# A change to a kernel

A Trainium2 kernel in raw Bass. Each change is traced through the code before it is run; then its result is given, and at the end why.

## The inputs

From the reference program:

~~~python
D_MODEL = 1024
BATCH = 1
SEQ = 256
DEPTH = 1
HEAD_DIM = 64
BRANCH_WIDTH = D_MODEL // 2
N_BRANCHES = 4
N_HEADS = BRANCH_WIDTH // HEAD_DIM
SSM_HEADS = N_HEADS
SSM_GROUPS = 2
SSM_STATE = 128
SSM_CONV = 4
SSM_CHUNK = 256
SSM_BC = SSM_GROUPS * SSM_STATE
SSM_CONV_DIM = BRANCH_WIDTH + 2 * SSM_BC
MOBA_BLOCK = 256
MOBA_TOPK = 3
MOBA_Q_CHUNK = 64
FOX_Q_BLOCK = 128
SWA_WINDOW = 128
SWA_KV_HEADS = 2
REL_BUCKETS = 32
REL_MAX_EXACT = REL_BUCKETS // 2
REL_MAX_DISTANCE = 1024
N_BIAS_HEADS = 2 * N_HEADS
D_FF = 256 * math.ceil(8 * D_MODEL / 3 / 256)
NORM_EPS = 1e-6
SPLIT_SIZES = (
    BRANCH_WIDTH,
    SSM_CONV_DIM,
    SSM_HEADS,
    3 * BRANCH_WIDTH,
    3 * BRANCH_WIDTH,
    N_HEADS,
    BRANCH_WIDTH,
    2 * SWA_KV_HEADS * HEAD_DIM,
    N_BRANCHES * D_MODEL,
)
D_IN_PROJ = sum(SPLIT_SIZES)
SPLIT_POINTS = [int(v) for v in np.cumsum(SPLIT_SIZES)[:-1]]
CHUNK = 64
Q_BLOCK = 128
N_MIX_HEADS = D_MODEL // HEAD_DIM
RWKV_DECAY_LORA = 64
def setup_inputs(seed=0):
    out = dict(first_inputs(seed))
    for name, value in second_inputs(seed + 1).items():
        if name != "x":
            out[name + "_2"] = value
    return out
def setup_inputs(seed=0):
    import zlib
    import numpy as np
    out = dict(_drawn_inputs(seed))
    spreads = {}
    factors = {'conv_b': 3.3,
     'sinks': 2.795,
     'rwkv_w2_2': 6.622,
     'rwkv_a0_2': 4.159,
     'rwkv_k_k_2': 118.866,
     'rwkv_k_a_2': 3.15,
     'rwkv_gn_g_2': 15.496,
     'rwkv_gn_b_2': 39.949,
     'mla_q_norm_g_2': 8.0,
     'mla_kv_norm_g_2': 8.0,
     'mla_q_qk_g_2': 8.0,
     'mla_k_qk_g_2': 8.0,
     'gdn_o_norm_g_2': 13.124,
     'ln_ffn_g_2': 3.564,
     'rwkv_r_k_2': 4.069}
    for name, (base, spread) in spreads.items():
        noise = np.random.default_rng([zlib.crc32(name.encode()), seed]).standard_normal(out[name].shape)
        drawn = base * np.exp(spread * noise) if base else spread * noise
        out[name] = jnp.asarray(drawn.astype(out[name].dtype))
    for name, factor in factors.items():
        out[name] = (out[name] * factor).astype(out[name].dtype)
    return out
~~~

## The kernel

This version passes the check below. Parts that the changes do not touch are left out, as marked.

~~~python
from contextlib import ExitStack
import concourse.bass as bass
from concourse import mybir
F32 = mybir.dt.float32
F32R = mybir.dt.float32r
I32 = mybir.dt.int32
ALU = mybir.AluOpType
ACT = mybir.ActivationFunctionType
AX_X = mybir.AxisListType.X
P = 128
S = 256
TT = S // P
D = 1024
KD = D // P
HD = 64
# ... lines 16 to 23 left out
RH = 6
MH, QK, NOPE, ROPE = 4, 96, 64, 32
NM = 2 * RH
LEVELS = 7
# ... lines 28 to 59 left out
GATE_PIECES = [(i, j) for i in range(8) for j in range(4)]
BIAS_LOADS = [(0, 8, 0, 0), (8, 4, 0, 20), (12, 4, 4, 24)]
# ... lines 62 to 69 left out
def columns(table):
    at, out = 0, {}
# ... lines 72 to 91 left out
def ring(names, banks, start=0):
    return [(name, banks[(start + k) % len(banks)]) for k, name in enumerate(names)]
HIGH = [4, 5, 6, 7]
ALL8 = [4, 5, 6, 7, 0, 1, 2, 3]
FILLS = norm_fills(0) + [(("table",), 4)]
# ... lines 97 to 105 left out
HALVES = [(0, 1), (2, 3), (4, 5)]
MATS = [(kind, g) for kind in ("by_b", "by_k") for both in HALVES for g in both]
def matrix(c, h):
    n = c * 3 + h // 2
    return 4 * (n // 2) + 2 * (h % 2) + n % 2
# ... lines 111 to 117 stand in the diff
         ("gd", 3): [("gv_T", 0), ("gv_T", 1), ("gk_T",), ("gn_ss",)], ("gd", 4): [("gn_r", 0), ("gn_r", 1)]}
def inverse_fills(fam):
    out = []
    for lv in range(1, LEVELS):
# ... lines 122 to 131 stand in the diff
FILL_USES = []
_seen = [0] * 8
for _name, _b in FILLS:
    FILL_USES.append(_seen[_b])
    _seen[_b] += 1
def build(nc, x, weights, params, params2, consts, tables, rel_bias, norm_final, positions, table_dram, out):
    with ExitStack() as ctx:
# ... lines 139 to 141 left out
        def sem(name):
            if name not in sems:
                sems[name] = ctx.enter_context(nc.semaphore(name))
            return sems[name]
# ... lines 146 to 149 left out
        def over(name, place, at, shape):
            return nc.alloc_sbuf_tensor_at(name, [P] + shape, F32R, offset=places[place] + 4 * at)
# ... lines 152 to 155 left out
        HT = placed("HT", [P, KD, S])
# ... lines 157 to 167 left out
        negident = sb("negident", [P, P])
        one_minus_mu = sb("one_minus_mu", [P, 11])
        ARENA = placed("ARENA", [P, 26112])
        OVER_HT, OVER_HN = over("OVER_HT", "HT", 0, [KD, S]), over("OVER_HN", "HN", 0, [KD, S])
        FIRST_HIGH, FIRST_LOW = over("FIRST_HIGH", "BIAS", 0, [KD, S]), over("FIRST_LOW", "BIAS", KD * S, [KD, S])
# ... lines 173 to 181 left out
        def area(at, *shape):
            n = 1
            for v in shape:
                n *= v
            a = ARENA[:, at:at + n]
            if len(shape) == 2:
                a = a.rearrange("p (a b) -> p a b", a=shape[0])
            return a
        def prm(name, j=0, n=1):
            a = PCOL[name][0] + j
            return PRM[:, a:a + n]
        P2 = BIAS[:, :, :].rearrange("p a b -> p (a b)")
# ... lines 194 to 202 stand in the diff
        TBL = ARENA[:, 8192:8192 + NT]
        def tbl(name):
            a, b = TCOL[name]
            return TBL[:, a:b]
        ident = cst("ident")
# ... lines 208 to 232 left out
        A3, KK, GM, BON, GG, LW, G3, E3, T3 = [area(2816 + 768 * i, 3, S) for i in range(9)]
        GZ = area(9728, 12, S)
        GQ, GK, GV, GGT = [GZ[:, 3 * i:3 * i + 3, :] for i in range(4)]
        GKB = area(12800, 3, S)
        GKE, GQD, GKD = [area(13568 + 384 * i, 3, P) for i in range(3)]
        BTk, KTk, GKT = [HN[:, 0, 384 * i:384 * (i + 1)] if i < 2 else area(14720, 384) for i in range(3)]
# ... lines 239 to 253 stand in the diff
        RR = area(23552, 2, 384)
        SA = area(24320, 2, 384)
        ST = area(25088 + 0, 3, HD)
# ... lines 257 to 264 left out
        YT2 = HT
# ... lines 266 to 271 left out
        def fill_arrived(eng, name):
            eng.wait_ge(sem("fills_written"), FILL_AT[name] + 1)
            return bank_of(name)
        def fill_out(ins, name):
            ins.then_inc(sem(f"fill_out{FILLS[FILL_AT[name]][1]}"), 1)
        def wait_fill_out(eng, name):
            f = FILL_AT[name]
            eng.wait_ge(sem(f"fill_out{FILLS[f][1]}"), FILL_USES[f] + 1)
# ... lines 280 to 369 left out
        def _(pe):
# ... lines 371 to 377 left out
            def open_fill(name):
                f = state["fill"]
                assert FILLS[f][0] == name, (FILLS[f], name)
                b = FILLS[f][1]
                if FILL_USES[f]:
                    pe.wait_ge(sem(f"fill_out{b}"), FILL_USES[f])
                return BK[b]
# ... lines 385 to 390 left out
            def close_fill(ins):
                state["fill"] += 1
                ins.then_inc(sem("fills_written"), 1)
# ... lines 394 to 402 left out
            def chunk(kind, i, k, n):
                slot, turn = weight_slots(kind, i)
                pe.wait_ge(sem(f"weights_in{slot}"), 16 * turn)
# ... lines 406 to 430 left out
            def product3(o, left, right, first=True, last=True, at=0):
                n = len(left[0])
                for k in range(n):
                    wait_operand(at + k)
# ... lines 435 to 479 left out
            first = (FIRST_HIGH, FIRST_LOW)
# ... lines 481 to 518 left out
            def scores(u):
# ... lines 520 to 531 left out
                pb, t = HD * (h % 2), h // 2
                if br == 4:
                    q, k = QTm[0:QK, h, :], KTm[0:QK, h, :]
                elif br == 3:
                    pb, t = HD * (h // 4), h % 4
# ... lines 537 to 632 left out
            def down(kind, high, low, nk, ready, fills):
# ... lines 634 to 637 left out
                for c in range(nk // 2):
                    w = split_piece(kind, c // 2, c % 2)
                    for k in range(2):
                        t = 2 * c + k
                        ready(t)
                        for tt in range(TT):
                            for dc in range(2):
                                ins = product3(o[2 * tt + dc][:, :],
                                               [[part[:, t, tt * P:(tt + 1) * P]] for part in (high, low)],
                                               [[part[:, k, dc * 512:(dc + 1) * 512]] for part in w],
                                               first=(t == 0), last=(t == nk - 1))
# ... lines 649 to 691 left out
            def head_sums(names, src, ready, count):
                pe.wait_ge(sem(ready), count)
                for o, t, last in tile_slots(names):
                    ins = pe.matmul(o, prm2("blockones", 0, P), src[:, t, :], start=True, stop=True)
                    if last:
                        close_fill(ins)
# ... lines 698 to 764 left out
            def row_sums(o, src):
                for c in range(2):
                    for t in range(3):
                        ins = pe.matmul(o[32 * c:32 * c + 32, :], HEADS[:, 32 * t:32 * t + 32], src[:, t, c * P:(c + 1) * P],
                                        start=(t == 0), stop=(t == 2))
                return ins
# ... lines 771 to 776 left out
            pe.wait_ge(sem("rw_squares"), 1)
# ... lines 778 to 811 left out
            def place(h):
                return HD * (h % 2), h // 2
            def head_pairs(kind):
                for gs in HALVES:
                    banks = open_halves((kind, gs[0]), (kind, gs[1]))
                    yield [(o, n, *PLACES[2 * g + n]) for n in range(2) for o, g in zip(banks, gs)]
            for spots in head_pairs("by_b"):
                for o, n, m, c, h in spots:
                    pb, t = place(h)
                    pe.matmul(o[:, n * S:n * S + P], A3[pb:pb + HD, t, c * P:(c + 1) * P],
                              R3[pb:pb + HD, t, c * P:(c + 1) * P], start=True, stop=True)
                for q in range(2):
                    for o, n, m, c, h in spots:
                        pb, t = place(h)
# ... lines 826 to 830 left out
            both = ARENA[:, 2048:2048 + 2 * 1536].rearrange("p (q w) -> p q w", q=2)
            for spots in head_pairs("by_k"):
                for o, n, m, c, h in spots:
                    pb, t = place(h)
# ... lines 835 to 861 left out
            def outputs(names, parts, state_q, state):
                for o, t, last in tile_slots(names):
                    for c in range(2):
                        for n, (a, b) in enumerate(parts):
                            for h in (2 * t, 2 * t + 1):
                                pb = HD * (h % 2)
# ... lines 868 to 875 left out
            def carried(name, keys):
                banks = open_halves((name, 0), (name, 1))
                for h in range(RH):
                    pb, t = place(h)
# ... lines 880 to 883 left out
            def inner_products(gs):
                banks = open_halves(("gqk", gs[0]), ("gqk", gs[1]))
                for n in range(2):
                    for o, g in zip(banks, gs):
                        m, c, h = PLACES[2 * g + n]
                        pb, t = place(h)
# ... lines 890 to 903 left out
            def rwkv_between(lv):
# ... lines 905 to 915 left out
                    for o, t, last in tile_slots([("beta", 0), ("beta", 1)]):
# ... lines 917 to 919 left out
                else:
                    for name, a in ((("g_e",), 512 + P), (("g_k",), 768)):
                        o = open_fill(name)
                        for t in range(3):
# ... lines 924 to 929 stand in the diff
                    o = open_fill(("st",))
                    for h in range(RH):
                        pb, t = place(h)
                        cols = slice(h * HD, (h + 1) * HD)
                        so = o[pb:pb + HD, t * HD:(t + 1) * HD]
# ... lines 935 to 938 left out
                elif lv == 2:
                    wait_fill_out(pe, ("r1", 0))
                    wait_fill_out(pe, ("r1", 1))
                    solve(("sa", 1), "rw", RR, 1)
                    inner_products(HALVES[1])
# ... lines 944 to 950 stand in the diff
                    wait_fill_out(pe, ("st",))
                    carried("r1", lambda t: KK[:, t, P:S])
                elif lv == 2:
                    wait_fill_out(pe, ("sa", 1))
                    pe.wait_ge(sem("b_masked"), 1)
                    outputs([("y", 0), ("y", 1)], [(SA, MB), (VT, MK)], lambda t: R3[:, t, P:S], ST)
                elif lv == 3:
                    for c in range(2):
                        o = open_fill(("gv_T", c))
# ... lines 960 to 979 stand in the diff
                for lv in range(1, LEVELS - 1):
                    for g in range(3):
                        pe.wait_ge(sem("masked_by_pool"), 15 * turn + 3 * (lv - 1) + g + 1)
                        if lv == 1:
                            pe.wait_ge(sem("inverse_started"), 3 * turn + g + 1)
# ... lines 985 to 1005 stand in the diff
                for g in range(3):
                    wait_fill_out(pe, (fam, "p", LEVELS - 1, g))
                    pe.wait_ge(sem("turned_by_dve"), 15 * turn + 12 + g + 1)
                    o = open_fill((fam, "tt", LEVELS - 1, g))
                    for n in range(4):
                        ins = pe.matmul(o[0:HD, n * HD:(n + 1) * HD], PMC[HD:P, 4 * g + n, :], um[HD:P, 4 * g + n, :],
                                        start=True, stop=True)
                    close_fill(ins)
            def wait_inverse(fam):
# ... lines 1015 to 1034 stand in the diff
            inverse("gd", delta_between, delta_after)
            wait_inverse("gd")
            for name in (("gv_T", 0), ("gv_T", 1), ("gk_T",)):
                wait_fill_out(pe, name)
            solve(("du", 0), "gd", GVT, 0)
            for b in range(4):
                pe.wait_ge(sem(f"fill_out{b}"), sum(bank == b for _, bank in FILLS))
# ... lines 1042 to 1059 left out
            for h in range(RH):
                pb, t = place(h)
# ... lines 1062 to 1106 left out
        def _(act):
# ... lines 1108 to 1118 left out
            def norm_stats(m):
# ... lines 1120 to 1134 left out
                if m != 2:
                    act.wait_ge(sem("rstd_ready"), m + 1)
                    act.activation(HN[:, 1, :], X[:, 1, :], ACT.Copy, scale=RSTD[:, 1:2]).then_inc(sem("hn1_ready"), 1)
            def split_high(k):
# ... lines 1139 to 1141 left out
                slot, turn = weight_slots(kind, i)
                act.wait_ge(sem(f"weights_in{slot}"), 16 * turn)
                if k >= 2 and kind != "out2":
                    wait_piece_used(act, k - 2)
                act.activation(piece_parts(k)[0], piece_source(k), ACT.Copy).then_inc(sem("pieces_high"), 1)
# ... lines 1147 to 1164 left out
            def gate_high(p):
                if p >= len(GATE_PIECES):
                    return
                slot, turn = weight_slots("gate", GATE_PIECES[p][0])
                act.wait_ge(sem(f"weights_in{slot}"), 16 * turn)
# ... lines 1170 to 1172 left out
                act.activation(high, src, ACT.Copy).then_inc(sem("gate_high"), 1)
            def conv_tap(n, release=True):
                job, half, _ = conv_tile(n)
# ... lines 1176 to 1187 left out
                if half and release:
                    act.wait_ge(sem("conv_tap"), n + 1)
                    act.sem_inc(sem(f"job_out{JOB_AT[job] % 4}"), 1)
# ... lines 1191 to 1202 left out
            def take_fill(name, dst, n, scale=1.0, rows=P):
                o = fill_arrived(act, name)
                fill_out(act.activation(dst, o[0:rows, 0:n], ACT.Copy, scale=scale), name)
            def flat(t):
                return t.rearrange("p a b -> p (a b)")
# ... lines 1208 to 1256 left out
            def take_probs_T(u):
# ... lines 1258 to 1262 left out
                act.activation(PT_[:, u % 2, :], BK[6][:, 0:384], ACT.Copy).then_inc(sem("probsT_by_act"), 1)
# ... lines 1264 to 1359 left out
            rows, levels = prm2("pair_rows", 0, 384), prm2("levels", 0, LEVELS * P).rearrange("p (l w) -> p l w", l=LEVELS)
            act.activation(LATE_ROWS[0:32, :], rows[HD:HD + 32, :], ACT.Copy)
            act.activation(LATE_ROWS[32:HD, :], rows[0:32, :], ACT.Copy)
            act.activation(levels[HD:P, 0:5, 0:HD], levels[HD:P, 0:5, HD:P], ACT.Copy).then_inc(sem("selectors_by_act"), 1)
# ... lines 1364 to 1366 left out
            act.activation(EALOG[0:RH, :], prm2("g_alog")[0:RH, :], ACT.Exp).then_inc(sem("a_ready"), 1)
# ... lines 1368 to 1386 left out
            act.activation(E3[:, :, :], E3[:, :, :], ACT.Exp).then_inc(sem("decay_exp"), 1)
# ... lines 1388 to 1417 left out
            act.activation(E3[:, :, :], GM[:, :, :], ACT.Exp, scale=-1.0).then_inc(sem("decay_exp"), 1)
# ... lines 1419 to 1432 left out
            take_fill(("b_T",), BTk, 384)
            take_fill(("k_T",), KTk, 384)
            for c in range(2):
                take_fill(("v_T", c), VT[:, c, :], 384)
# ... lines 1437 to 1452 stand in the diff
                    o = fill_arrived(act, (fam, "p", LEVELS - 1, g))
                    fill_out(act.activation(flat(PMC[HD:P, 4 * g:4 * g + 4, :]), o[HD:P, 0:256], ACT.Copy),
                             (fam, "p", LEVELS - 1, g))
                act.wait_ge(sem("turned_by_dve"), 15 * turn + 15)
                act.activation(VD[fam][HD:P, :, :], UM[fam][HD:P, :, :], ACT.Copy).then_inc(sem("halves_by_act"), 1)
                for g in range(3):
                    o = fill_arrived(act, (fam, "tt", LEVELS - 1, g))
                    fill_out(act.activation(flat(VD[fam][0:HD, 4 * g:4 * g + 4, :]), o[0:HD, 0:256], ACT.Copy, scale=-1.0),
                             (fam, "tt", LEVELS - 1, g))
            def rwkv_between(lv):
                if lv == 1:
                    for c in range(2):
                        take_fill(("av", c), RR[:, c, :], 384, -1.0)
                elif lv == 5:
                    for g in range(3):
# ... lines 1468 to 1473 stand in the diff
                elif lv == 4:
# ... lines 1475 to 1483 stand in the diff
                    row_roots(("gn_ss",), NROWS, P, 1.0 / HD, 1)
                elif lv == 5:
                    act.wait_ge(sem("y2_ready"), 1)
                    act.activation(OVER_HN[:, 0:3, :], YT2[:, 0:3, :], ACT.Copy).then_inc(sem("y2_high"), 1)
# ... lines 1488 to 1500 left out
            for t in range(3):
                act.wait_ge(sem("y2_ready"), 2 + t)
                act.activation(OVER_HN[:, 5 + t, :], YT2[:, 5 + t, :], ACT.Copy).then_inc(sem("y2_high"), 1)
# ... lines 1504 to 1525 left out
        def _(dve):
            steps = [0]
            def link(ins):
                steps[0] += 1
                ins.then_inc(sem("dve_steps"), 1)
                dve.wait_ge(sem("dve_steps"), steps[0])
            def bc(ap, shape):
                return ap.to_broadcast(shape)
            def flat(t):
                return t.rearrange("p a b -> p (a b)")
# ... lines 1536 to 1582 left out
            def conv_taps(n):
                job, half, _ = conv_tile(n)
# ... lines 1585 to 1633 left out
            dve.sem_inc(sem("params_halved"), 1)
# ... lines 1635 to 1665 left out
            def gate_low(p):
# ... lines 1667 to 1670 left out
                dve.tensor_tensor(low, src, high.bitcast(F32), ALU.subtract).then_inc(sem("gate_split"), 1)
# ... lines 1672 to 1791 left out
            for c in range(FF1_CHUNKS):
# ... lines 1793 to 1803 left out
                dve.sem_inc(sem(f"job_out{JOB_AT['ffn1', c, 1] % 4}"), 1)
# ... lines 1805 to 1844 left out
            def squares(m, dst, name):
                dve.tensor_tensor(dst[:, :, :], m[:, :, :], m[:, :, :], ALU.mult).then_inc(sem(name), 1)
            def means(names, dst, scale, eps, done):
# ... lines 1848 to 1852 left out
                dve.sem_inc(sem(done), 1)
# ... lines 1854 to 1864 left out
            dve.sem_inc(sem("latent_means"), 1)
# ... lines 1866 to 1885 left out
            dve.tensor_tensor(E3[:, :, :], GM[:, :, :], LW[:, :, :], ALU.subtract).then_inc(sem("decay_sums"), 1)
# ... lines 1887 to 1925 left out
            dve.sem_inc(sem("mla_qk_ready"), 1)
# ... lines 1927 to 1932 left out
            dve.sem_inc(sem("beta_in"), 1)
# ... lines 1934 to 1973 left out
            ins.then_inc(sem("rw_squares"), 1)
# ... lines 1975 to 1980 left out
            dve.tensor_tensor(KK[:, :, :], KK[:, :, :], E3[:, :, :], ALU.mult).then_inc(sem("alpha_ready"), 1)
# ... lines 1982 to 1988 left out
            dve.tensor_tensor(A3[:, :, :], A3[:, :, :], E3[:, :, :], ALU.mult).then_inc(sem("rw_factors"), 1)
# ... lines 1990 to 1996 left out
            job_out(dve.scalar_tensor_tensor(out=flat(GGT[:, 1:3, :]), in0=flat(GGT[:, 1:3, :]), scalar=1.0,
                                             in1=job_bank(("in2", 6, 1))[:, :], op0=ALU.add, op1=ALU.mult),
# ... lines 1999 to 2021 stand in the diff
                if lv < LEVELS - 2:
                    dve.transpose(flat(um), flat(tm)).then_inc(sem("turned_by_dve"), 1)
                else:
                    dve.transpose(um[0:32, :, 32:HD], tm[32:HD, :, 0:32])
                    dve.transpose(um[HD:96, :, 32:HD], tm[96:P, :, 0:32]).then_inc(sem("turned_by_dve"), 1)
# ... lines 2027 to 2032 stand in the diff
                        after(lv)
                part(LEVELS - 1)
                dve.wait_ge(sem("halves_by_act"), 1 if fam == "rw" else 2)
                for g in range(3):
                    fill_arrived(dve, (fam, "tt", LEVELS - 1, g))
                    dve.memset(UM[fam][HD:P, 4 * g:4 * g + 4, :], 0.0).then_inc(sem("halves_zeroed"), 1)
            def rwkv_between(lv):
# ... lines 2040 to 2070 left out
                elif lv == 6:
                    o = fill_arrived(dve, ("g_e",))[:, 0:384].rearrange("p (t w) -> p t w", t=3)
                    dve.tensor_tensor(GKE[:, :, :], o, GKB[:, :, P:S], ALU.mult)
# ... lines 2074 to 2079 stand in the diff
                    r = rhs[:, 1, :].rearrange("p (t q w) -> p q t w", q=2, w=HD)[:, par]
# ... lines 2081 to 2086 stand in the diff
                    fill_out(dve.tensor_tensor(m, o, m, ALU.mult), ("gqk", g))
            def delta_between(lv):
                if lv == 1:
# ... lines 2090 to 2094 left out
                    fill_out(ins, ("st",))
                    inner_products(HALVES[0])
                elif lv == 2:
                    inner_products(HALVES[1])
# ... lines 2099 to 2115 stand in the diff
                        .then_inc(sem("y2_split"), 1)
            def delta_after(lv):
                if lv == 1:
                    wait_fill_out(dve, ("av", 1))
                    subtract_state("r1", RR)
                elif lv == 4:
# ... lines 2122 to 2131 stand in the diff
                        .then_inc(sem("y2_split"), 1)
            for g in range(3):
                dve.wait_ge(sem("strict_by_act"), 2 * g + 2)
                start_inverse("rw", g)
            for g in range(6):
                o = fill_arrived(dve, ("by_k", g))[:, :].rearrange("p (n q w) -> p n q w", n=2, q=2)
                for q, dst, mask in ((1, SK, "strict"), (0, MK, "incl")):
                    ins = dve.tensor_tensor(dst[:, 2 * g:2 * g + 2, :], o[:, :, q, :],
# ... lines 2140 to 2156 stand in the diff
            fill_out(dve.tensor_copy(flat(ST), o[:, 0:3 * HD]), ("gst",))
            wait_fill_out(dve, ("gv_T", 1))
            subtract_state("gr1", GVT)
# ... lines 2160 to 2175 left out
            for name, tiles in ((("o_r", 0), (0, 1)), (("o_r", 1), (2,))):
                o = fill_arrived(dve, name)
                for n, t in enumerate(tiles):
                    ins = dve.tensor_tensor(YT2[:, 5 + t, :], GKB[:, t, :], o[:, n * S:(n + 1) * S], ALU.mult)
                    ins.then_inc(sem("y2_ready"), 1)
                    if t:
                        last_low(t - 1)
                dve.wait_ge(sem("y2_ready"), 2 + tiles[-1])
                dve.sem_inc(sem(f"fill_out{FILLS[FILL_AT[name]][1]}"), 1)
# ... lines 2185 to 2206 left out
        def _(pool):
            wait_fill_out(pool, ("table",))
            pool.dma_start(table_dram, PT_[0:2 * NH, 0, :].unsqueeze(1).to_broadcast([2 * NH, P, 384])).then_inc(sem("table_stored"), 16)
            pool.wait_ge(sem("table_stored"), 16)
            def load_bias(n):
                row, heads, at, used = BIAS_LOADS[n]
# ... lines 2213 to 2216 left out
                pool.dma_start(HEAD_BIAS[:, at:at + heads, :], diagonal).then_inc(sem(f"bias_in{n}"), 16)
# ... lines 2218 to 2261 left out
            pool.wait_ge(sem("rw_squares"), 2)
            pool.wait_ge(sem("decay_exp"), 3)
            pool.tensor_tensor(K3[:, :, :], K3[:, :, :], E3[:, :, :], ALU.mult)
# ... lines 2265 to 2285 stand in the diff
    from concourse.bass_utils import run_bass_kernel_spmd as run
    a = {k: np.asarray(v) for k, v in inputs.items()}
    f32 = np.float32
# ... lines 2289 to 2301 left out
    r, k, v, zw_za, zg, lat, gd = np.split(w2, np.cumsum([384, 384, 384, 128, 128, 416]), axis=1)
    rw = np.concatenate([zw_za, zg, k, v, r], axis=1)
# ... lines 2304 to 2322 left out
    def rows(v, at=0):
# ... lines 2324 to 2333 left out
    levels = []
    for lv in range(LEVELS):
# ... lines 2336 to 2363 left out
    after = np.where(key >= t, 0.0, NEG)
# ... lines 2365 to 2384 left out
~~~

## The check

Each version is built for the chip and then run in the instruction-level simulator with its race detector on. The run must end, and the outputs must be finite and agree with the reference within bounds. A version can fail by a data race, a semaphore race, a deadlock, NaN or inf, wrong values, a read of memory that it has not written, or a refusal by the build. The simulator fills memory that was never written with NaN and refuses most reads of bytes that still belong to an earlier tile.

## Change 1, to the kernel above

~~~diff
--- before.py
+++ after.py
@@ -111,7 +111,7 @@
 PLACES = sorted((matrix(c, h), c, h) for c in range(2) for h in range(RH))
 BETWEEN = {("rw", 1): [("av", 0), ("av", 1)], ("rw", 2): [("gq_r", 0), ("gq_r", 1)], ("rw", 3): [("gk_r", 0), ("gk_r", 1)],
            ("rw", 4): [("decay", g) for g in range(3)], ("rw", 5): [("beta", 0), ("beta", 1)],
-           ("rw", 6): [("g_e",), ("g_k",)],
+           ("rw", 6): [("g_e",), ("g_k",)] + [("gkk", g) for both in HALVES for g in both],
            ("gd", 1): [("st",), ("gqk", 0), ("gqk", 1)], ("gd", 2): [("sa", 1), ("gqk", 2), ("gqk", 3)],
            ("gd", 3): [("gn_mean", 0), ("gn_mean", 1), ("gqk", 4), ("gqk", 5)]}
 AFTER = {("gd", 1): [("r1", 0), ("r1", 1)], ("gd", 2): [("y", 0), ("y", 1)],
@@ -122,10 +122,9 @@
         out += [(fam, "p", lv, g) for g in range(3)] + BETWEEN.get((fam, lv), [])
         out += [(fam, "t" if lv < LEVELS - 1 else "tt", lv, g) for g in range(3)] + AFTER.get((fam, lv), [])
     return out
-GKK = [("gkk", g) for both in HALVES for g in both]
 POST = [("du", 0), ("gst",), ("gr1", 0), ("gr1", 1), ("du", 1), ("o", 0), ("o", 1), ("o_ss",),
         ("o_r", 0), ("o_r", 1)]
-FILLS += ring(MATS + inverse_fills("rw") + GKK + [("sa", 0)] + inverse_fills("gd"), ALL8)
+FILLS += ring(MATS + inverse_fills("rw") + [("sa", 0)] + inverse_fills("gd"), ALL8)
 FILLS += ring(POST, HIGH)
 FILLS += norm_fills(3) + [(("down2", b), 4 + b) for b in range(4)]
 FILL_AT = {name: k for k, (name, _) in enumerate(FILLS)}
@@ -194,9 +193,9 @@
         def prm2(name, j=0, n=1):
             a = P2COL[name][0] + j
             return P2[:, a:a + n]
-        def level_mask(lv):
+        def level_mask(lv, n=4):
             at = (0, P + HD, 2 * P + HD, 3 * P + HD, 4 * P + HD, 6 * P)[lv]
-            return prm2("levels", at, HD).unsqueeze(1).to_broadcast([P, 4, HD])
+            return prm2("levels", at, HD).unsqueeze(1).to_broadcast([P, n, HD])
         def cst(name):
             a, b = CCOL[name]
             return CST[:, a:b]
@@ -239,15 +238,17 @@
         VT = HN[:, 1, 0:768].rearrange("p (c w) -> p c w", c=2)
         GVT = area(15104, 2, 384)
         GSQ = [GKB, area(13568, 3, S)]
-        ATC = area(15872, NM, P)
+        STRICT = {"rw": area(15872, NM, P), "gd": area(8192, NM, P)}
+        CORNERS = area(15104, NM, HD)
+        YE, YQ = area(15872, 3, S), area(16640, 3, S)
         TMC, UMR, PMC, AN0, AN1, VDR = [area(17408 + 768 * i, NM, HD) for i in range(6)]
-        ANEG = [AN0, AN1]
+        AIN = [AN0, AN1]
         UMG, VDG = area(2816, NM, HD), area(25280, NM, HD)
         UM, VD = {"rw": UMR, "gd": UMG}, {"rw": VDR, "gd": VDG}
         MB = area(22016, NM, P)
         MK, SK = area(2816 + 768 * 5, NM, P), area(8192, NM, P)
         GAT = area(0, NM, P)
-        EYE, EYES = over("EYE", "ARENA", 1536, [P]), over("EYES", "ARENA", 1536 + P, [256])
+        EYES = area(1536, HD)
         GROWS = HN[0:HD, 0, 768:1024]
         KROWS, NROWS = HN[0:HD, 1, 768:896], HN[0:HD, 1, 896:1024]
         LATE_ROWS, HEADS = NF[:, 512:896], NF[:, 896:992]
@@ -924,6 +925,17 @@
                             ins = pe.matmul(o[:, t * P:(t + 1) * P], pair_rows(t), SM8[0:RH, a:a + P],
                                             start=True, stop=True)
                         close_fill(ins)
+                    wait_fill_out(pe, ("beta", 1))
+                    for spots in head_pairs("gkk"):
+                        for q in range(2):
+                            for o, n, m, c, h in spots:
+                                pb, t = place(h)
+                                a = c * P + q * HD
+                                ins = pe.matmul(o[q * HD:(q + 1) * HD, n * P:(n + 1) * P - q * HD],
+                                                GK[pb:pb + HD, t, a:a + HD], GKB[pb:pb + HD, t, a:(c + 1) * P],
+                                                start=True, stop=True)
+                                if q == 1 and n == 1:
+                                    close_fill(ins)
             def delta_between(lv):
                 if lv == 1:
                     wait_fill_out(pe, ("sa", 0))
@@ -944,7 +956,7 @@
                 elif lv == 3:
                     wait_fill_out(pe, ("y", 0))
                     wait_fill_out(pe, ("y", 1))
-                    head_sums([("gn_mean", 0), ("gn_mean", 1)], E3, "rw_squares", 2)
+                    head_sums([("gn_mean", 0), ("gn_mean", 1)], YE, "rw_squares", 2)
                     inner_products(HALVES[2])
             def delta_after(lv):
                 if lv == 1:
@@ -960,20 +972,21 @@
                         for t in range(3):
                             ins = pe.transpose(o[:, t * P:(t + 1) * P], GV[:, t, c * P:(c + 1) * P], ident)
                         close_fill(ins)
+                    wait_fill_out(pe, ("g_k",))
                     o = open_fill(("gk_T",))
                     for t in range(3):
                         ins = pe.transpose(o[:, t * P:(t + 1) * P], GKD[:, t, :], ident)
                     close_fill(ins)
                     pe.wait_ge(sem("rw_squares"), 3)
-                    close_fill(row_sums(open_fill(("gn_ss",))[:, 0:P], T3))
+                    close_fill(row_sums(open_fill(("gn_ss",))[:, 0:P], YQ))
                 elif lv == 4:
                     pe.wait_ge(sem("norm_rows"), 3)
                     spread_rows([("gn_r", 0), ("gn_r", 1)], NROWS)
-            def block_products(o, g, left, right, first):
+            def block_products(o, g, left, right):
                 for n in range(4):
                     for b in (0, HD):
                         ins = pe.matmul(o[b:b + HD, n * HD:(n + 1) * HD], left[b:b + HD, 4 * g + n, :],
-                                        right[b:b + HD, 4 * g + n, :], start=first, stop=(first or n == 3))
+                                        right[b:b + HD, 4 * g + n, :], start=True, stop=True)
                 return ins
             def inverse(fam, part, after=None):
                 um, vd, turn = UM[fam], VD[fam], 0 if fam == "rw" else 1
@@ -985,21 +998,20 @@
                         else:
                             wait_fill_out(pe, (fam, "t", lv - 1, g))
                         o = open_fill((fam, "p", lv, g))
-                        pe.matmul(o[:, 0:256], EYE[:, :], EYES[:, :], start=True, stop=False)
-                        close_fill(block_products(o, g, ANEG[lv % 2], TMC, False))
+                        close_fill(block_products(o, g, AIN[lv % 2], TMC))
                     part(lv)
                     for g in range(3):
                         wait_fill_out(pe, (fam, "p", lv, g))
                         if lv > 1:
                             pe.wait_ge(sem("turned_by_dve"), 15 * turn + 3 * (lv - 2) + g + 1)
-                        close_fill(block_products(open_fill((fam, "t", lv, g)), g, um, PMC, True))
+                        close_fill(block_products(open_fill((fam, "t", lv, g)), g, um, PMC))
                     if after:
                         after(lv)
                 for g in range(3):
                     wait_fill_out(pe, (fam, "t", LEVELS - 2, g))
                     o = open_fill((fam, "p", LEVELS - 1, g))
                     for n in range(4):
-                        ins = pe.matmul(o[HD:P, n * HD:(n + 1) * HD], ATC[0:HD, 4 * g + n, HD:P], TMC[0:HD, 4 * g + n, :],
+                        ins = pe.matmul(o[HD:P, n * HD:(n + 1) * HD], STRICT[fam][0:HD, 4 * g + n, HD:P], TMC[0:HD, 4 * g + n, :],
                                         start=True, stop=True)
                     close_fill(ins)
                 part(LEVELS - 1)
@@ -1015,20 +1027,8 @@
                 for g in range(3):
                     wait_fill_out(pe, (fam, "tt", LEVELS - 1, g))
                 pe.wait_ge(sem("halves_zeroed"), 3 if fam == "rw" else 6)
-            pe.wait_ge(sem("eyes_ready"), 1)
             inverse("rw", rwkv_between)
             wait_inverse("rw")
-            wait_fill_out(pe, ("beta", 1))
-            wait_fill_out(pe, ("g_k",))
-            for spots in head_pairs("gkk"):
-                for q in range(2):
-                    for o, n, m, c, h in spots:
-                        pb, t = place(h)
-                        a = c * P + q * HD
-                        ins = pe.matmul(o[q * HD:(q + 1) * HD, n * P:(n + 1) * P - q * HD], GK[pb:pb + HD, t, a:a + HD],
-                                        GKB[pb:pb + HD, t, a:(c + 1) * P], start=True, stop=True)
-                        if q == 1 and n == 1:
-                            close_fill(ins)
             for c in range(2):
                 wait_fill_out(pe, ("av", c))
             solve(("sa", 0), "rw", RR, 0)
@@ -1437,16 +1437,14 @@
             take_fill(("yM_T",), flat(YT2[:, 3:5, :]), 512)
             for g in range(6):
                 o = fill_arrived(act, ("by_b", g))[:, :].rearrange("p (n q w) -> p n q w", n=2, q=2)
-                act.activation(ATC[:, 2 * g:2 * g + 2, :], o[:, :, 1, :], ACT.Copy).then_inc(sem("strict_by_act"), 1)
+                act.activation(STRICT["rw"][:, 2 * g:2 * g + 2, :], o[:, :, 1, :], ACT.Copy).then_inc(sem("strict_by_act"), 1)
                 fill_out(act.activation(MB[:, 2 * g:2 * g + 2, :], o[:, :, 0, :], ACT.Copy), ("by_b", g))
             def inverse(fam, part, after=None):
                 turn = 0 if fam == "rw" else 1
                 for lv in range(1, LEVELS - 1):
                     for g in range(3):
-                        take_fill((fam, "p", lv, g), flat(PMC[:, 4 * g:4 * g + 4, :]), 256, -1.0)
+                        take_fill((fam, "p", lv, g), flat(PMC[:, 4 * g:4 * g + 4, :]), 256)
                     part(lv)
-                    for g in range(3):
-                        take_fill((fam, "t", lv, g), flat(TMC[:, 4 * g:4 * g + 4, :]), 256)
                     if after:
                         after(lv)
                 for g in range(3):
@@ -1468,6 +1466,16 @@
                         wait_fill_out(act, ("decay", g))
                         m = GAT[:, 4 * g:4 * g + 4, :]
                         act.activation(m, m, ACT.Exp).then_inc(sem("gdn_decay_exp"), 1)
+                    act.wait_ge(sem("gdn_decay_exp"), 3)
+                    for q in range(2):
+                        half = slice(q * HD, (q + 1) * HD)
+                        ins = act.activation(CORNERS[half], GAT[half, :, half], ACT.Copy)
+                    ins.then_inc(sem("corners_by_act"), 1)
+                elif lv == 6:
+                    for n in range(6):
+                        o = fill_arrived(act, ("gkk", n))
+                        ins = act.activation(flat(STRICT["gd"][:, 2 * n:2 * n + 2, :]), o[:, 0:2 * P], ACT.Copy)
+                        fill_out(ins, ("gkk", n))
             def delta_between(lv):
                 if lv == 2:
                     take_fill(("sa", 1), SA[:, 1, :], 384)
@@ -1475,9 +1483,10 @@
                     act.activation(OVER_HN[:, 3:5, :], YT2[:, 3:5, :], ACT.Copy).then_inc(sem("y2_high"), 1)
             def delta_after(lv):
                 if lv == 2:
-                    take_fill(("y", 0), flat(E3[:, 0:2, :]), 512)
-                    take_fill(("y", 1), E3[:, 2, :], S)
+                    take_fill(("y", 0), flat(YE[:, 0:2, :]), 512)
+                    take_fill(("y", 1), YE[:, 2, :], S)
                 elif lv == 3:
+                    act.wait_ge(sem("decayed_by_pool"), 4)
                     for c in range(2):
                         take_fill(("gv_T", c), GVT[:, c, :], 384)
                     take_fill(("gk_T",), GKT, 384)
@@ -1999,23 +2008,26 @@
                     ("in2", 6, 1))
             wait_fill_out(dve, ("g_ss",))
             dve.reciprocal(GROWS, GROWS).then_inc(sem("norm_rows"), 1)
-            eyes = EYES[:, :].rearrange("p (n w) -> p n w", n=4)
+            eyes = bc(EYES.unsqueeze(1), [P, 4, HD])
             dve.wait_ge(sem("selectors_by_act"), 1)
             at = prm2("levels", P, 4 * P).rearrange("p (l w) -> p l w", l=4)
             dve.transpose(at[:, :, HD:P], at[:, :, 0:HD]).then_inc(sem("masks_turned"), 1)
             fill_arrived(dve, ("v_T", 1))
-            dve.tensor_copy(EYE[:, :], ident)
             for q in range(2):
                 half = slice(q * HD, (q + 1) * HD)
-                ins = dve.tensor_copy(eyes[half], bc(negident[half, half].unsqueeze(1), [HD, 4, HD]))
+                ins = dve.tensor_copy(EYES[half], negident[half, half])
             link(ins)
-            dve.sem_inc(sem("eyes_ready"), 1)
             def start_inverse(fam, g):
                 um, tm = UM[fam][:, 4 * g:4 * g + 4, :], TMC[:, 4 * g:4 * g + 4, :]
-                link(dve.tensor_tensor(um, ATC[:, 4 * g:4 * g + 4, 0:HD], level_mask(0), ALU.mult))
-                link(dve.scalar_tensor_tensor(out=um, in0=um, scalar=-1.0, in1=eyes.bitcast(F32), op0=ALU.mult,
+                at = STRICT[fam][:, 4 * g:4 * g + 4, 0:HD]
+                link(dve.tensor_tensor(um, at, level_mask(0) if fam == "rw" else um, ALU.mult))
+                link(dve.scalar_tensor_tensor(out=um, in0=um, scalar=-1.0, in1=eyes, op0=ALU.mult,
                                               op1=ALU.subtract))
                 dve.transpose(flat(tm), flat(um)).then_inc(sem("inverse_started"), 1)
+            def update(fam, lv, g):
+                tm = flat(TMC[:, 4 * g:4 * g + 4, :])
+                o = fill_arrived(dve, (fam, "t", lv, g))
+                fill_out(dve.tensor_tensor(tm, tm, o[:, 0:256], ALU.subtract), (fam, "t", lv, g))
             def turn(fam, lv, g):
                 um, tm = UM[fam][:, 4 * g:4 * g + 4, :], TMC[:, 4 * g:4 * g + 4, :]
                 wait_fill_out(dve, (fam, "t", lv, g))
@@ -2027,6 +2039,8 @@
             def inverse(fam, part, after=None):
                 for lv in range(1, LEVELS - 1):
                     part(lv)
+                    for g in range(3):
+                        update(fam, lv, g)
                     for g in range(3):
                         turn(fam, lv, g)
                     if after:
@@ -2074,6 +2088,10 @@
                     fill_out(dve.tensor_tensor(GQD[:, :, :], o, GQ[:, :, P:S], ALU.mult), ("g_e",))
                     o = fill_arrived(dve, ("g_k",))[:, 0:384].rearrange("p (t w) -> p t w", t=3)
                     fill_out(dve.tensor_tensor(GKD[:, :, :], o, GK[:, :, 0:P], ALU.mult), ("g_k",))
+                    dve.wait_ge(sem("first_masks_by_pool"), 2)
+                    for g in range(3):
+                        wait_fill_out(dve, ("gkk", 2 * g + 1))
+                        start_inverse("gd", g)
             def subtract_state(name, rhs):
                 for par in range(2):
                     o = fill_arrived(dve, (name, par))
@@ -2081,6 +2099,7 @@
                     src = o[:, 0:3 * HD].rearrange("p (t w) -> p t w", t=3)
                     fill_out(dve.tensor_tensor(r, r, src, ALU.subtract), (name, par))
             def inner_products(gs):
+                dve.wait_ge(sem("decayed_by_pool"), 1)
                 for g in gs:
                     m = GAT[:, 2 * g:2 * g + 2, :]
                     o = fill_arrived(dve, ("gqk", g))[:, 0:2 * P].rearrange("p (n w) -> p n w", n=2)
@@ -2099,17 +2118,17 @@
                 elif lv == 3:
                     for name, a, b in ((("gn_mean", 0), 0, 2), (("gn_mean", 1), 2, 3)):
                         o = fill_arrived(dve, name)
-                        e = flat(E3[:, a:b, :])
+                        e = flat(YE[:, a:b, :])
                         fill_out(dve.scalar_tensor_tensor(out=e, in0=o[:, 0:(b - a) * S], scalar=-1.0 / HD, in1=e,
                                                           op0=ALU.mult, op1=ALU.add), name)
                         wait_fill_out(dve, name)
-                    squares(E3, T3, "rw_squares")
+                    squares(YE, YQ, "rw_squares")
                     inner_products(HALVES[2])
                 elif lv == 4:
                     wait_fill_out(dve, ("gn_ss",))
                     dve.reciprocal(NROWS, NROWS).then_inc(sem("norm_rows"), 1)
                     for t in range(3):
-                        dve.scalar_tensor_tensor(out=E3[:, t, :], in0=E3[:, t, :], scalar=prm2("gn_g", t),
+                        dve.scalar_tensor_tensor(out=YE[:, t, :], in0=YE[:, t, :], scalar=prm2("gn_g", t),
                                                  in1=GG[:, t, :], op0=ALU.mult, op1=ALU.mult)
                     dve.wait_ge(sem("y2_high"), 1)
                     dve.tensor_tensor(OVER_HT[:, 3:5, :], YT2[:, 3:5, :], OVER_HN[:, 3:5, :].bitcast(F32), ALU.subtract)\
@@ -2122,10 +2141,10 @@
                     dve.wait_ge(sem("y2_split"), 1)
                     for name, a, b in ((("gn_r", 0), 0, 2), (("gn_r", 1), 2, 3)):
                         o = fill_arrived(dve, name)
-                        e = flat(E3[:, a:b, :])
+                        e = flat(YE[:, a:b, :])
                         fill_out(dve.tensor_tensor(e, e, o[:, 0:(b - a) * S], ALU.mult), name)
                         wait_fill_out(dve, name)
-                    dve.tensor_tensor(YT2[:, 0:3, :], E3[:, :, :], BON[:, :, :], ALU.add).then_inc(sem("y2_ready"), 1)
+                    dve.tensor_tensor(YT2[:, 0:3, :], YE[:, :, :], BON[:, :, :], ALU.add).then_inc(sem("y2_ready"), 1)
                 elif lv == 5:
                     dve.wait_ge(sem("y2_high"), 2)
                     dve.tensor_tensor(OVER_HT[:, 0:3, :], YT2[:, 0:3, :], OVER_HN[:, 0:3, :].bitcast(F32), ALU.subtract)\
@@ -2140,17 +2159,6 @@
                                             bc(prm2(mask, 0, P).unsqueeze(1), [P, 2, P]), ALU.mult)
                 fill_out(ins, ("by_k", g))
             inverse("rw", rwkv_between)
-            for n in range(6):
-                o = fill_arrived(dve, ("gkk", n))[:, 0:2 * P].rearrange("p (n w) -> p n w", n=2)
-                dve.wait_ge(sem("gdn_decay_exp"), n // 2 + 1)
-                at, decay = ATC[:, 2 * n:2 * n + 2, :], GAT[:, 2 * n:2 * n + 2, :]
-                dve.tensor_tensor(at[0:HD, :, :], o[0:HD, :, :], decay[0:HD, :, :], ALU.mult)
-                ins = dve.tensor_tensor(at[HD:P, :, 0:HD], o[HD:P, :, 0:HD], decay[HD:P, :, HD:P], ALU.mult)
-                fill_out(ins, ("gkk", n))
-                if n % 2:
-                    wait_fill_out(dve, ("gkk", n))
-                    dve.sem_inc(sem("strict_by_dve"), 1)
-                    start_inverse("gd", n // 2)
             inverse("gd", delta_between, delta_after)
             split_low(PIECE_AT["out2", 0, 0])
             o = fill_arrived(dve, ("gst",))
@@ -2265,21 +2273,43 @@
             pool.tensor_tensor(R3[:, :, :], R3[:, :, :], GM[:, :, :], ALU.mult).then_inc(sem("factors_by_pool"), 1)
             pool.wait_ge(sem("factors_by_pool"), 1)
             pool.wait_ge(sem("masks_turned"), 1)
-            for fam, strict, turn in (("rw", "strict_by_act", 0), ("gd", "strict_by_dve", 1)):
-                for lv in range(1, LEVELS - 1):
-                    for g in range(3):
-                        pool.wait_ge(sem(strict), (g + 1) * (1 if turn else 2))
-                        if lv > 2:
-                            fill_arrived(pool, (fam, "p", lv - 2, g))
-                        elif turn:
-                            fill_arrived(pool, ("rw", "p", (5, 4)[lv - 1], g))
-                        pool.tensor_tensor(ANEG[lv % 2][:, 4 * g:4 * g + 4, :], ATC[:, 4 * g:4 * g + 4, 0:HD],
-                                           level_mask(lv), ALU.mult).then_inc(sem("masked_by_pool"), 1)
-                if turn == 0:
-                    for g in range(6):
-                        wait_fill_out(pool, ("by_b", g))
-                    pool.tensor_tensor(MB[:, :, :], MB[:, :, :], prm2("incl", 0, P).unsqueeze(1).to_broadcast([P, NM, P]),
-                                       ALU.mult).then_inc(sem("b_masked"), 1)
+            def masks(fam, lv):
+                for g in range(3):
+                    if lv > 2:
+                        fill_arrived(pool, (fam, "p", lv - 2, g))
+                    elif fam == "gd":
+                        fill_arrived(pool, ("rw", "p", 4, g))
+                    pool.tensor_tensor(AIN[lv % 2][:, 4 * g:4 * g + 4, :], STRICT[fam][:, 4 * g:4 * g + 4, 0:HD],
+                                       level_mask(lv), ALU.mult).then_inc(sem("masked_by_pool"), 1)
+            pool.wait_ge(sem("strict_by_act"), 6)
+            for lv in range(1, LEVELS - 1):
+                masks("rw", lv)
+            for g in range(6):
+                wait_fill_out(pool, ("by_b", g))
+            pool.tensor_tensor(MB[:, :, :], MB[:, :, :], prm2("incl", 0, P).unsqueeze(1).to_broadcast([P, NM, P]),
+                               ALU.mult).then_inc(sem("b_masked"), 1)
+            pool.wait_ge(sem("corners_by_act"), 1)
+            for lv, first in enumerate((UMG, VDG)):
+                pool.tensor_tensor(first[:, :, :], CORNERS[:, :, :], level_mask(lv, NM), ALU.mult)\
+                    .then_inc(sem("first_masks_by_pool"), 1)
+            pool.wait_ge(sem("first_masks_by_pool"), 2)
+            strict = STRICT["gd"]
+            for g in range(3):
+                fill_arrived(pool, ("rw", "p", 5, g))
+                wait_fill_out(pool, ("gkk", 2 * g + 1))
+                pool.tensor_tensor(AIN[1][:, 4 * g:4 * g + 4, :], strict[:, 4 * g:4 * g + 4, 0:HD],
+                                   VDG[:, 4 * g:4 * g + 4, :], ALU.mult).then_inc(sem("masked_by_pool"), 1)
+            pool.wait_ge(sem("masked_by_pool"), 18)
+            pool.tensor_tensor(strict[0:HD, :, HD:P], strict[0:HD, :, HD:P], GAT[0:HD, :, HD:P], ALU.mult)\
+                .then_inc(sem("decayed_by_pool"), 1)
+            pool.wait_ge(sem("decayed_by_pool"), 1)
+            for g in range(3):
+                pool.wait_ge(sem("inverse_started"), 3 + g + 1)
+                at = strict[:, 4 * g:4 * g + 4, 0:HD]
+                pool.tensor_tensor(at, at, CORNERS[:, 4 * g:4 * g + 4, :], ALU.mult).then_inc(sem("decayed_by_pool"), 1)
+            pool.wait_ge(sem("decayed_by_pool"), 4)
+            for lv in range(2, LEVELS - 1):
+                masks("gd", lv)
 def kernel(**inputs):
     import numpy as np
     import concourse.bacc as bacc
~~~

### Trace

1. The hunks in order.
 - BETWEEN and FILLS: six `gkk` fills move from after `inverse_fills("rw")` into `("rw", 6)`, after `g_e` and `g_k`. The ring still uses eight banks.
 - `level_mask` takes a count `n`.
 - Areas: `STRICT` rw 15872 and gd 8192, CORNERS 15104, YE 15872, YQ 16640, EYES 1536. ATC, ANEG and EYE go.
 - PE `rwkv_between`: `gkk` products at level 6. Later PE hunks use YE and YQ, wait for `g_k` before `gk_T`, drop the identity matmul and the `eyes_ready` wait, and use `STRICT[fam]`.
 - ACT: writes `STRICT["rw"]`, copies `p` without sign, no longer takes `t`, writes CORNERS at level 5, gains an `elif lv == 6` drain of `gkk`, takes `y` into YE, and waits for `decayed_by_pool` 4.
 - DVE: EYES setup, new `update`, `start_inverse("gd")` moved into level 6, a wait for `decayed_by_pool` 1, YE/YQ, and the old `gkk` loop removed.
 - Pool: masks restructured, with first masks in UMG and VDG and decays in place.

2. Areas. One `[3, S]` area is 768 words, so E3 is 8192 to 8960 and T3 8960 to 9728. SK is 8192 to 9728, exactly where `STRICT["gd"]` lies. CORNERS, 12 × 64 = 768 words, is 15104 to 15872 and coincides with GVT. YE and YQ fill 15872 to 17408, the rw strict area. UMG at 2816 covers A3. VDG is 25280 to 26048, inside 26112. Nothing leaves the arena.

3. Does GVT overwrite CORNERS too soon? ACT writes GVT after `act.wait_ge(sem("decayed_by_pool"), 4)`. The pool increments once for the late corner and three times for the groups, each group reading CORNERS. The count is 1 + 3 = 4, so that line closes it.

4. Does the pool's read of GAT race the DVE multiplication in `inner_products`? The pool reads `GAT[0:HD, :, HD:P]` in the instruction that brings `decayed_by_pool` to 1, and DVE waits for 1. ACT's CORNERS reads precede it through `corners_by_act`. Closed.

5. `update`, trip lv = 1, g = 0. `fill_arrived(dve, (fam, "t", lv, g))` comes before `tm - o`. PE's `p` product that read TMC was issued earlier than `t`, and the Trainium skill's TensorE page says matmuls complete in program order. `turn` then waits for the fill's release, as does PE's next `p`. One PSUM input and one SBUF input are legal for VectorE. A middle trip (lv 3) and the last (lv 5) have the same chain. Closed.

6. AIN reuse: masks for lv 3 rewrite `AIN[1]` group g after `fill_arrived(pool, (fam, "p", 1, g))`, so the product that read it has ended. For gd, lv 1 waits on `("rw","p",5,g)` and lv 2 on `("rw","p",4,g)`. Closed.

7. TMC is rewritten by `start_inverse("gd", g)` during rw level 6. PE reads TMC for `p` level 6 before `part(LEVELS - 1)`, and the DVE write waits for a `gkk` release, whose products are issued after that. No overwrite, provided the release happens.

8. Who releases `gkk`? The only printed releaser is now ACT: `fill_out(ins, ("gkk", n))` under `elif lv == 6` of ACT's `rwkv_between`. The DVE loop that used to do it, `fill_out(ins, ("gkk", n))` after `inverse("rw", rwkv_between)`, is deleted. So which ACT line calls that function with 6?
 ACT's `inverse` is fully printed. Its hunk ends at old line 1452, `for g in range(3):`, and the following lines are the `p` level 6 copies into PMC, `act.wait_ge(sem("turned_by_dve"), 15 * turn + 15)`, the VD copy, the three `tt` takes, then `def rwkv_between(lv)`. Counting from 1453, nine lines reach 1461 and the definition is 1462; old line 1468 then falls where the next hunk starts. Nothing is hidden between.
 In it `part(lv)` stands only inside `for lv in range(1, LEVELS - 1)`, that is lv = 1 to 5. PE has `part(LEVELS - 1)` and DVE has it as well; ACT has not. The level 6 branch is not reached from `inverse`.

9. Could an omitted line after the definitions (old 1488 to 1500) call `rwkv_between(6)`? Those lines are unseen, but the ring decides it. Number the fills from rw `p` level 6: p0, p1, p2 are 0 to 2, `g_e` 3, `g_k` 4, `gkk` 0 to 5 are 5 to 10, `tt` 0 to 2 are 11 to 13. Banks repeat every eight, so `tt` 2 (13) takes the bank of `gkk` 0 (5).
 `open_fill` does `pe.wait_ge(sem(f"fill_out{b}"), FILL_USES[f])`, and that count includes `gkk` 0's release. ACT's `inverse("rw", ...)` must pass `fill_arrived(act, (fam, "tt", 5 + 1, 2))` before it returns. A call placed after `inverse` would therefore come after a wait that depends on it. A call before `inverse` would wait on fills not yet produced, while ACT has not drained `p` level 1. Either position stops.

10. The machine's run at this point. PE does p level 6, `g_e`, `g_k` and the `gkk` products: `gkk` 3, 4, 5 (positions 8 to 10) use the banks of p0 to p2, which ACT releases, so PE gets through. `tt` 0 and 1 use the banks of `g_e` and `g_k`, released by DVE. PE then waits at `tt` 2 for `gkk` 0. ACT sits at `tt` 2 arrival. DVE, inside `rwkv_between(6)`, sits at `wait_fill_out(dve, ("gkk", 1))` for g = 0. The pool sits at `wait_fill_out(pool, ("gkk", 1))`. No engine can increment any of these: a cycle across four engines, on every schedule.

11. Do other places fail before it? `first_masks_by_pool` reaches 2 after `corners_by_act`, which ACT sends at lv 5; this is met. The UMG write over A3 follows PE's `by_b` through decay fill, DVE, ACT and pool. The SK overwrite would not happen, since its writer is the branch never reached. EYES is ordered by `link(ins)` on the same engine. `gkk` operands wait for `("beta", 1)`, an earlier fill. The omitted lines for GKB and decay are unchanged and are not judged.

12. Weighing. Everything traced up to rw level 5 is ordered, and the numbers (`masked_by_pool` 15 for rw, then 18) agree. The fault is the missing ACT drain of `gkk`: the code has a branch for level 6 and no caller, and the bank ring makes even a late caller too late. The first failure expected is a hang at the end of the rw inverse, with PE at `tt` 2, ACT at its arrival, and DVE and the pool at `gkk` 1. The forecast is a deadlock.

Verdict before the run: it deadlocks (chance of passing: 4 in 100).

### Result

The version deadlocked.

~~~text
DeadlockException: Deadlock detected!
simulate(): machine quiescent with 43 timeline(s) still parked — deadlock:
  core 0 I-10377: parked on SemWait { wait: SyncWait { sync_type: semaphore, id: 110, ant_name: Some("fill_out7"), wait_mode: sem_ge_imm, wait_value: Some(22), wait_reg: None }, receive_overhead_ns: 35 }
  core 0 I-197: parked on SemWait { wait: SyncWait { sync_type: semaphore, id: 104, ant_name: Some("pieces_split"), wait_mode: sem_ge_imm, wait_value: Some(76), wait_reg: None }, receive_overhead_ns: 0 }
  core 0 I-5153: parked on SemWait { wait: SyncWait { sync_type: semaphore, id: 109, ant_name: Some("fill_out6"), wait_mode: sem_ge_imm, wait_value: Some(22), wait_reg: None }, receive_overhead_ns: 29 }
  core 0 I-8299: parked on SemWait { wait: SyncWait { sync_type: semaphore, id: 114, ant_name: Some("fills_written"), wait_mode: sem_ge_imm, wait_value: Some(127), wait_reg: None }, receive_overhead_ns: 8 }
[cut]
~~~

## Trying a fix

Steps 8 and 10 found it. By the ring from `MATS`, `gkk` 0 and `tt` 2 share bank 6 and `gkk` 1 has bank 7: `fill_out6` at 22 is PE's wait, `fill_out7` at 22 is for `gkk` 1; `fills_written` 127 is likely ACT's. ACT's `inverse` needs the level 6 call before `tt`.

~~~diff
--- before.py
+++ after.py
@@ -1452,4 +1452,5 @@
                     fill_out(act.activation(flat(PMC[HD:P, 4 * g:4 * g + 4, :]), o[HD:P, 0:256], ACT.Copy),
                              (fam, "p", LEVELS - 1, g))
+                part(LEVELS - 1)
                 act.wait_ge(sem("turned_by_dve"), 15 * turn + 15)
                 act.activation(VD[fam][HD:P, :, :], UM[fam][HD:P, :, :], ACT.Copy).then_inc(sem("halves_by_act"), 1)
~~~

ACT first releases the three `p` banks that `gkk` 3 to 5 need, then drains all six `gkk` fills before it waits for `tt`, as PE and DVE order them. For gd, `delta_between` has no level 6 branch in ACT. The new risks lie in code that now runs for the first time: the full copy takes the unwritten quarter of each `gkk` product, stale but likely finite and unused, and the SK area is overwritten. A pass is likely. Chance of passing: 82 in 100.

The patched version passed the check.

The run confirms that draining `gkk` in ACT's `inverse`, before its wait for `tt`, cures the deadlock, in the simulator only, as the patched version was not run on a chip. The call adds no semaphore and gives up no part of the change; ACT's VD copy now follows the drain. Giving `fill_out6` at 22 to PE rests partly on left-out fills.

## Why change 1 failed

The rule that decides the case comes from the code: a `wait_ge` needs its increments, and an engine must not wait on a fill whose bank is freed only by its own later work. The Trainium skill's page on debugging hangs lists unsatisfiable semaphore waits, so a chip would likely hang as well (not run).

Before the change, DVE drained `gkk` after `inverse("rw", ...)`, when every `tt` fill had already been opened, so no bank in the inverse depended on a level 6 branch in ACT.

The trace in hindsight. Step 8 decided it, and step 9 showed that even a caller in the left-out lines would come too early or, through the ring, too late. The counts hold: the line count to the definition, positions 5 and 13 sharing a bank, 1 + 3 = 4, and 15 then 18. Step 10 is wrong to call it a cycle across four engines: the releases of `gkk` stand only in ACT's level 6 branch, which has no caller, so PE waits for a release of `gkk` 0 and DVE and the pool for one of `gkk` 1 that never come, while ACT waits behind PE for `tt` 2.

In step 11 the chain "through decay fill, DVE, ACT and pool" rests partly on left-out lines, because the writer of the decays into `GAT` is not printed. The patched version passed with the same area overlays, so the branch that had no caller before the patch, with its write over SK, raised no fault in the simulator.

To carry over. When a fill's release moves from one engine to a level callback of another, check that the new engine's own loop calls that callback at that level, and before its first wait on a fill that reuses the same bank.
